# A change to a kernel

A Trainium2 kernel in raw Bass. Each change is traced through the code before it is run; then its result is given, and at the end why.

## The inputs

From the reference program:

~~~python
D_MODEL = 1024
BATCH = 1
SEQ = 512
DEPTH = 2
HEAD_DIM = 64
A_HEADS = 8
A_KV_HEADS = 2
B_GROUPS = ((128, 1), (512, 4), (2048, 16))
B_HEADS_PER_GROUP = 4
B_HEADS = len(B_GROUPS) * B_HEADS_PER_GROUP
GRID_W = 64
ROPE_THETA = 10000.0
Q_BLOCK = 128
N_EXPERTS = 16
N_GROUPS = 4
EXPERTS_PER_GROUP = N_EXPERTS // N_GROUPS
TOP_K = 2
D_EXPERT = 256
LN_EPS = 1e-5
RMS_EPS = 1e-6
DN_ALPHA = (2.0 * DEPTH) ** 0.25
DN_BETA = (8.0 * DEPTH) ** -0.25
A_Q = A_HEADS * HEAD_DIM
A_KV = A_KV_HEADS * HEAD_DIM
B_W = B_HEADS * HEAD_DIM
B_OUT = B_HEADS_PER_GROUP * HEAD_DIM
N_IN = A_Q + 2 * A_KV + 3 * B_W + 2 * D_MODEL
IN_SPLITS = (A_Q, A_Q + A_KV, A_Q + 2 * A_KV, A_Q + 2 * A_KV + B_W,
             A_Q + 2 * A_KV + 2 * B_W, A_Q + 2 * A_KV + 3 * B_W)
EPS = 1e-6
D_FF = 4 * D_MODEL
N_EVEN = (DEPTH + 1) // 2
N_ODD = DEPTH // 2
CHUNK = 128
BLOCK_Q = 128
REL_BUCKETS = 32
REL_MAX_DIST = 128
N_BIAS_HEADS = 8
SSD_D_INNER = D_MODEL
SSD_HEAD_DIM = 64
SSD_GROUPS = 4
def setup_inputs(seed=0):
    out = dict(first_inputs(seed))
    for name, value in second_inputs(seed + 1).items():
        if name != "x":
            out[name + "_2"] = value
    return out
def setup_inputs(seed=0):
    import zlib
    import numpy as np
    out = dict(_drawn_inputs(seed))
    spreads = {}
    factors = {'b_ada': 3.191,
     'q_norm_g': 8.0,
     'k_norm_g': 21.918,
     'router_bias': 2.669,
     'e_conv_b_2': 5.899,
     'e_D_2': 16.072,
     'o_sinks_2': 8.0}
    for name, (base, spread) in spreads.items():
        noise = np.random.default_rng([zlib.crc32(name.encode()), seed]).standard_normal(out[name].shape)
        drawn = base * np.exp(spread * noise) if base else spread * noise
        out[name] = jnp.asarray(drawn.astype(out[name].dtype))
    for name, factor in factors.items():
        out[name] = (out[name] * factor).astype(out[name].dtype)
    return out
~~~

## The kernel

This version passes the check below. Parts that the changes do not touch are left out, as marked.

~~~python
import itertools
import math
from contextlib import ExitStack, contextmanager
import numpy as np
import concourse.bass as bass
from concourse import mybir
F32 = mybir.dt.float32
F32R = mybir.dt.float32r
ALU = mybir.AluOpType
ACT = mybir.ActivationFunctionType
AX = mybir.AxisListType.X
P = 128
S = 512
NT = S // P
D = 1024
# ... lines 16 to 32 left out
SSD_HEADS, SSD_GROUPS, SSD_STATE = 16, 4, 128
# ... lines 34 to 37 left out
def fresh(name):
    return f"{name}_{next(_serial)}"
# ... lines 40 to 47 left out
def stage(nc, names):
    nc.reset_free_semaphores(sorted(nc.free_semaphores))
    with ExitStack() as c:
        sems = [c.enter_context(nc.semaphore(fresh(n))) for n in names.split()]
        with nc.Block() as block:
            yield (block, *sems)
        nums = sorted(s.num for s in sems)
        assert nums == list(range(nums[0], nums[-1] + 1))
        nc.multi_engine_barrier(nc.engines, sems_to_clear=range(nums[0], nums[-1] + 1))
def bcast(ap, axis, n):
    u = ap.unsqueeze(axis)
    return u.to_broadcast([n if i == axis else d for i, d in enumerate(u.shape)])
def chain(pe, out, lhs, rhs, ks, first=True, last=True):
    for i, k in enumerate(ks):
        mm = pe.matmul(out, lhs(k), rhs(k), start=first and i == 0, stop=last and i == len(ks) - 1)
# ... lines 63 to 70 left out
def warm_up(k, pe, bank, n=12):
    for _ in range(n):
        pe.matmul(k.ps[:, bank, 0:P], k.ident[:], k.ident[:], start=True, stop=True)
class Weights:
    NAMES = "half0_landed half1_landed high_done low_done half_read"
# ... lines 76 to 172 left out
        self.nc, self.A, self.K = nc, A, K
        sb = lambda n, s: c.enter_context(nc.sbuf_tensor(fresh(n), s, F32))
# ... lines 175 to 180 left out
        self.ps = c.enter_context(nc.psum_tensor("ps", [P, 8, 512], F32))
        self.sums = nc.dram_tensor("mod_sums", [2, P, 32 * P], F32, kind="Internal").ap()
# ... lines 183 to 198 left out
        raw = lambda i, a, b: self.ring[:, i, 0:a * b].rearrange("p (k n) -> p k n", k=a)
# ... lines 200 to 202 left out
def split_products(pe, W, u, i, outs, weight, other, ks, weight_left, first=True, last=True):
# ... lines 204 to 212 left out
def feature_unit(k, pe, W, hT, u, b, before=None):
    for i in range(2):
        if before is not None:
            before(i)
        wv = [W.part(a, i, KD, 256) for a in range(2)]
        split_products(pe, W, u, i, [k.ps[:, 4 * b + 2 * i + m, :] for m in range(2)], lambda a, m, q: wv[a][:, q, m * P:(m + 1) * P],
                       lambda a, m, q: hT[a][:, q, :], range(KD), True).then_inc(W.read, 1)
def token_unit(k, pe, W, hT, u, b, n, kt=KD, before=None):
# ... lines 221 to 227 left out
def start_up(k, x_source, w, b):
    nc, A = k.nc, k.A
    with ExitStack() as c:
        craw = c.enter_context(nc.sbuf_tensor(fresh("craw"), [P, 2, KD], F32))
        slots = c.enter_context(nc.sbuf_tensor(fresh("first_slots"), [P, 4, KD, 512], F32))
        acc = c.enter_context(nc.sbuf_tensor(fresh("first_acc"), [P, 4, 512], F32))
        H = 8
# ... lines 235 to 297 left out
class SideColumns:
    NAMES = "cols0_landed cols1_landed cols_sum cols_step"
    COUNT = 12
    def __init__(self, k, c, sems, which, width):
        self.k, self.which, self.width = k, which, width
        self.landed, (self.sum, self.step) = sems[0:2], sems[2:4]
        self.slots = c.enter_context(k.nc.sbuf_tensor(fresh("cols_slots"), [P, 2, KD, width], F32))
        self.acc = c.enter_context(k.nc.sbuf_tensor(fresh("cols_acc"), [P, self.COUNT * width], F32))
# ... lines 306 to 311 left out
        V, slot, acc, cond = self.k.nc.vector, self.slots[:, i], self.acc[:, bass.ds(at, self.width)], self.k.cond[:, self.which, :]
# ... lines 313 to 319 left out
    NAMES = ("row_landed rows_made row_out tile_done y_out half_sq y_sum y_root x_added x_sq x_root in_made turned high_out low_out "
             "gate_out hand_step")
    def __init__(self, k, c, sems, y, out, xn, junk, sums=None, gains=None, rows=None, whole=False, late_rows=None):
        sb = lambda name, s: c.enter_context(k.nc.sbuf_tensor(fresh(name), s, F32))
        self.k, self.y, self.out, self.xn, self.junk, self.sums, self.gains, self.whole = k, y, out, xn, junk, sums, gains, whole
# ... lines 325 to 334 left out
        ps = self.k.ps
# ... lines 336 to 359 left out
        for r, bank in zip((4, 5), self.gate_banks()):
# ... lines 361 to 418 left out
        V, y, x = self.k.nc.vector, self.y[:, t, :], self.k.x[:, t, :]
# ... lines 420 to 424 left out
        V, xn = self.k.nc.vector, self.xn[:, t % 2, :]
# ... lines 426 to 513 left out
    link = Link(dve, hand.step)
    link.n = hand.started
# ... lines 516 to 556 left out
    NAMES = "start_done gated sq_made ms_made rooted y_made turned high_out low_out head_step"
    def __init__(self, k, c, sems, src, out, nh, before=None, after=None, column=None, row=None, squares=None):
        sb = lambda name, s: c.enter_context(k.nc.sbuf_tensor(fresh(name), s, F32))
        self.k, self.src, self.out, self.nh, self.before, self.after, self.column, self.row = k, src, out, nh, before, after, column, row
# ... lines 561 to 564 left out
        self.link = None
# ... lines 566 to 570 left out
        self.link = Link(dve, self.step)
# ... lines 572 to 591 left out
    def scaled(self, dve, t):
        V, y, m = self.k.nc.vector, self.src[:, t, :], self.ms[:, t, :]
        dve.wait_ge(self.rooted, t + 1)
        self.link(V.reciprocal(m, m))
        if self.row is not None:
            V.scalar_tensor_tensor(y, y, m, self.row, ALU.mult, ALU.mult).then_inc(self.y_made, 1)
            return
        ins = V.tensor_tensor(self.per_head(y), self.per_head(y), bcast(m, 2, D // self.nh), ALU.mult)
        if self.after is not None:
            self.link(ins)
            ins = V.tensor_tensor(y, y, self.after[:, t, :], ALU.mult)
        ins.then_inc(self.y_made, 1)
# ... lines 604 to 622 left out
        V, cols = self.k.nc.vector, slice(t * P, (t + 1) * P)
# ... lines 624 to 634 left out
        W = Weights(k, sems[0:5])
        out = pair_of(nc, c, "normedT", [P, KD, S])
        H = Heads(k, c, sems[5:15], out=out, **heads)
# ... lines 638 to 747 left out
        W = Weights(k, sems[0:5])
# ... lines 749 to 804 left out
class SidePieces:
    NAMES = "piece0_landed piece1_landed piece2_landed piece3_landed sum0_stored sum1_stored piece_used piece_step"
    WIDTH, ROWS = 512, 2
    EACH = KD // ROWS
    def __init__(self, k, c, sems, which, src, dst, slots=4):
        self.n = slots
        self.k, self.which, self.src, self.dst = k, which, src, dst
        self.landed, self.stored, (self.used, self.step) = sems[0:4], sems[4:6], sems[6:8]
        self.slots = c.enter_context(k.nc.sbuf_tensor(fresh("pieces"), [P, self.n, self.ROWS, self.WIDTH], F32))
        self.acc = c.enter_context(k.nc.sbuf_tensor(fresh("piece_sums"), [P, 2, self.WIDTH], F32))
# ... lines 815 to 824 left out
        V, (s, r) = self.k.nc.vector, divmod(j, self.EACH)
        slot, acc, cond = self.slots[:, j % self.n], self.acc[:, s % 2, :], self.k.cond[:, self.which(s), :]
# ... lines 827 to 846 left out
    NAMES = "b_landed sums_landed ones_done b_done sum_done mod_done"
    def __init__(self, k, c, sems, sums, b, n, out, plus_one, gains, acc=None, banks=(6, 7)):
        sb = lambda n_, s: c.enter_context(k.nc.sbuf_tensor(fresh(n_), s, F32))
        self.k, self.sums, self.b, self.n, self.out, self.plus_one, self.gains = k, sums, b, n, out, plus_one, gains
        self.b_landed, self.landed, self.ones_done, self.b_done, self.sum_done, self.mod_done = sems
        self.acc = sb("sums", [P, n, P]) if acc is None else acc
        self.raw, self.ones, self.bcol = sb("braw", [n + 16, P]), sb("ones_m", [P, 1]), sb("bcol", [P, n + 16])
# ... lines 854 to 878 left out
        V, k, n, nr, bcol, out = self.k.nc.vector, self.k, self.n, self.nr, self.bcol, self.out
# ... lines 880 to 889 left out
    NAMES = "router_landed w_split"
    def __init__(self, k, c):
        sb = lambda n, s, t=F32: c.enter_context(k.nc.sbuf_tensor(fresh(n), s, t))
        self.k = k
        self.wr, self.wp = sb("wr", [P, KD, N_EXP]), pair_of(k.nc, c, "wr", [P, KD, N_EXP])
        self.rb, self.before = sb("rb", [P, N_EXP]), sb("before_sb", [P, 4, 4])
        self.steps, self.first_of, self.tri = sb("steps", [P, STEPS]), sb("first_of", [P, N_EXP, N_EXP]), sb("tri_sb", [P, P])
# ... lines 897 to 907 left out
        V = self.k.nc.vector
# ... lines 909 to 916 left out
def norm_to_hT(k, out, rms, eps, scale, shift, affine=None, store=None, src=None, mod=None, router=None, ahead=None, reload=None):
# ... lines 918 to 922 left out
        sb = lambda n, s: c.enter_context(nc.sbuf_tensor(fresh(n), s, F32))
        xn = k.ring[:].rearrange("p b n -> p (b n)").rearrange("p (t d) -> p t d", t=NT)
        ex, st, mv = sb("less_high", [P, 4, S]), sb("stats", [P, NT, 2, 6]), sb("mv", [P, NT, 2])
# ... lines 926 to 1108 left out
        sb = lambda n, s: c.enter_context(nc.sbuf_tensor(fresh(n), s, F32))
# ... lines 1110 to 1113 left out
        cs = sb("cs", [P, 2, NT, 32])
# ... lines 1115 to 1118 left out
        W = Weights(k, sems[0:5])
# ... lines 1120 to 1267 left out
    back = k.scratch[0:S * 256]
# ... lines 1269 to 1284 left out
def attention(k, units, loads=(), space=None, late=(), ahead=None):
    nc = k.nc
    with ExitStack() as c:
        sb = lambda n, s: c.enter_context(nc.sbuf_tensor(fresh(n), s, F32))
        idle = k.ring[:].rearrange("p b n -> p (b n)").rearrange("p (a n) -> p a n", a=8) if space is None else space
        pr, sc, pT = idle[:, 0:4], idle[:, 4:6], idle[:, 6:8]
        bank = (0, 1, 6, 7)
# ... lines 1292 to 1295 left out
        block, s_ready, max_done, exp_done, t_ready, t_out, o_ready, o_out, step, moved = c.enter_context(
            stage(nc, "s_ready max_done exp_done t_ready t_out o_ready o_out step moved"))
        N = len(units)
        n_moved = 16 * sum(len(pairs) for pairs in loads)
        first_bias = next((i for i, u in enumerate(units) if u.get("bias") is not None), N)
        W = lambda u: units[u]["k"].shape[-1]
# ... lines 1302 to 1400 left out
def branches(k, w_in, wa, wb, wo, hT, T, tail_of, sums, b, g1, g2, w_side):
# ... lines 1402 to 1406 left out
    with ExitStack() as c:
# ... lines 1408 to 1411 left out
        ones = sb("ones_b", [P, P])
        M, f, t1 = sb("Mx", [P, 16]), sb("fg", [P, 3, 16]), sb("t1c", [P, 16])
# ... lines 1414 to 1642 left out
def moe(k, l, hT, wg, wu, wd, grow, router):
    nc = k.nc
    G = N_EXP // EPG
    U = BlockUnits()
    with ExitStack() as c:
        sb = lambda n, s, t=F32: c.enter_context(nc.sbuf_tensor(fresh(n), s, t))
        rb, before, first_of, tri = router.rb, router.before, router.first_of, router.tri
        more_rows, overflow, first_row, to_overflow = (router.steps[:, a:b] for a, b in ((0, 3), (3, 10), (10, 26), (26, 42)))
        ones, ident_r = sb("ones_r", [P, P]), sb("ident_r", [P, P], F32R)
# ... lines 1652 to 1670 left out
        raw = lambda s: raw_sep[:, U.slot(s), :] if U.slot(s) < 2 else k.ring[:, U.slot(s) - 2, :]
# ... lines 1672 to 1981 left out
def first_layer(k, l, last_store):
    nc, A = k.nc, k.A
    kp = lambda ap: ap.rearrange("l (k p) n -> l p k n", p=P)[l]
    sums, next_sums = k.sums[0], k.sums[1]
    WIDE = SidePieces.WIDTH
    with ExitStack() as c:
        sb = lambda n, s: c.enter_context(nc.sbuf_tensor(fresh(n), s, F32))
        g1, g2 = sb("g1row", [P, D]), sb("g2row", [P, D])
        with ExitStack() as m:
            hT = pair_of(nc, m, "hT", [P, KD, S])
            T = {"qa": m.enter_context(nc.sbuf_tensor(fresh("qa"), [P, NT, 512], F32))}
            with ExitStack() as q:
# ... lines 1994 to 2004 left out
                with ExitStack() as b:
                    band, cls = (b.enter_context(nc.sbuf_tensor(fresh(n), s, F32)) for n, s in (("band", [P, 3, BG, 256]), ("cls", [P, 2, BG, P])))
# ... lines 2007 to 2034 left out
def dilated_units(T, band, cls):
    units = []
    for t in range(NT):
        for h in range(BG):
            p0, u = 64 * (h % 2), T["U0"][:, t, h, :]
            units.append(dict(q=T["q0T"][p0:p0 + 64, h // 2, t * P:(t + 1) * P],
                              k=T["k0T"][p0:p0 + 64, h // 2, t * P:t * P + 256],
                              bias=band[:, 0 if t == 0 else 2 if t == NT - 1 else 1, h, :],
                              v=[T["v0"][:, t + j, h * HD:(h + 1) * HD] for j in range(2)],
                              out=u[:, 0:HD], l=u[:, HD:HD + 1], m=u[:, HD + 1:HD + 2]))
            for g in range(2):
                u = T[f"U{g + 1}"][:, t, h, :]
                i = 2 * g + h // 2
                units.append(dict(q=T["qcT"][p0:p0 + 64, i, t * P:(t + 1) * P], k=T["kcT"][p0:p0 + 64, i, t * P:(t + 1) * P],
                                  bias=cls[:, g, h, :], v=[T["vc"][:, t, (4 * g + h) * HD:(4 * g + h + 1) * HD]],
# ... lines 2050 to 2056 left out
def project(k, w, hT, plan, loads=(), side_of=None, slots=3, ahead=None):
    nc = k.nc
    N = len(plan)
    with ExitStack() as c:
# ... lines 2061 to 2129 left out
        def _(dve):
            dve.nop().then_inc(W.low, 2)
            def move_out(u):
                _c, n, major, f, dst = plan[u]
                if f == "silu" or major == "few":
                    if u:
                        dve.wait_ge(free_dve, u)
                    dve.nop().then_inc(free_dve, 1)
# ... lines 2138 to 2142 left out
                last.then_inc(free_dve, 1)
# ... lines 2144 to 2152 left out
            dve.wait_ge(free_dve, N)
def conv_projection(k, w, hT, xbc, z, T, side_of, ahead):
    nc, A = k.nc, k.A
    plan = [(3072, SSD_HEADS, "few")] + [(1024 + 512 * s, 512, "xbc") for s in range(4)] + [(512 * s, 512, "z") for s in range(2)]
    U = len(plan)
    until = (2, 4, 6, 8, 10, 11, 12)
# ... lines 2159 to 2167 stand in the diff
        tile = lambda u, m: 4 * (u - 1) + m
        @block.sync
        def _(sp):
            def weights(u, i):
                c0, n, kind = plan[u]
                if kind == "xbc":
                    W.load(sp, u, i, [(W.raw(i, KD, 256), w[:, :, c0 + 256 * i:c0 + 256 * (i + 1)])])
                else:
                    W.load(sp, u, i, [(W.raw(i, KD // 2, n), w[:, 4 * i:4 * i + 4, c0:c0 + n])])
# ... lines 2177 to 2182 stand in the diff
                side.load(sp, j)
            for u in range(U):
                if 1 <= u < U - 1:
                    weights(u + 1, 0)
                    weights(u + 1, 1)
                for j in pieces[u]:
# ... lines 2189 to 2194 stand in the diff
            def small_ones(i):
                if i == 0:
                    return
                pe.wait_ge(free_act, 1)
                for t in range(NT):
# ... lines 2200 to 2205 stand in the diff
                        mm = pe.transpose(k.ps[:, bank + q - q0, t * P:(t + 1) * P], xbc[:, q, 3 + t * P:3 + (t + 1) * P], k.ident[:])
                    mm.then_inc(t_done, 1)
            def first_tiles(i):
                if i:
                    pe.wait_ge(free_act, 5)
                    pe.wait_ge(free_dve, 4)
                    pe.wait_ge(silu_done, 4)
                    token_major(0, 0)
            def second_tiles(i):
                if i:
                    pe.wait_ge(free_act, 6)
                    pe.wait_ge(silu_done, 8)
                    token_major(4, 4)
            W.start_read(pe)
            for i in range(2):
                wv = [W.part(a, i, KD // 2, SSD_HEADS) for a in range(2)]
                split_products(pe, W, 0, i, [k.ps[0:SSD_HEADS, 0, :]], lambda a, m, q: wv[a][:, q - 4 * i, :],
                               lambda a, m, q: hT[a][:, q, :], range(4 * i, 4 * i + 4), True, first=i == 0, last=i == 1).then_inc(W.read, 1)
            feature_unit(k, pe, W, hT, 1, 1, before=small_ones)
            pe.wait_ge(dt_out, 1)
            pe.wait_ge(taps_out, 2)
            feature_unit(k, pe, W, hT, 2, 0)
# ... lines 2228 to 2234 stand in the diff
            pe.wait_ge(t_out, 4)
            token_unit(k, pe, W, hT, 6, 0, 512, before=second_tiles)
            pe.wait_ge(t_out, 8)
            pe.wait_ge(silu_done, 12)
            token_major(4, 8)
        @block.scalar
        def _(act):
            def tap(q):
                if q >= 3:
                    act.wait_ge(silu_done, q - 2)
                nc.scalar.activation(cv[:, q % 3, :], xbc[:, q, 0:S], ACT.Identity, scale=taps[:, q:q + 1], bias=taps[:, 64 + q:65 + q]).then_inc(first_tap, 1)
            def silu(q):
                act.wait_ge(conv_done, q + 1)
                nc.scalar.activation(xbc[:, q, 3:3 + S], cv[:, q % 3, :], ACT.Silu).then_inc(silu_done, 1)
            def token_major(bank, q0):
                for q in range(q0, q0 + 4):
                    act.wait_ge(t_done, q + 1)
                    dst = T["xh"][:, :, q * P:(q + 1) * P] if q < 8 else T["Bt"][:, :, q - 8, :]
                    nc.scalar.copy(dst, k.ps[:, bank + q - q0, :].rearrange("p (t n) -> p t n", t=NT)).then_inc(t_out, 1)
            def move_out(u):
# ... lines 2255 to 2264 left out
                last.then_inc(free_act, 1)
            W.split_high(act, 0, 0, 16, words(0))
            W.split_high(act, 0, 1, 16, words(0))
            for u in range(1, U + 1):
                conv = 1 <= u - 2 <= 4
                if u < U:
                    W.split_high(act, u, 0, 16 * u + 16)
# ... lines 2272 to 2281 stand in the diff
                    act.wait_ge(free_dve, u - 2)
                    for m in range(3):
                        tap(tile(u - 2, m))
# ... lines 2285 to 2289 left out
                if conv:
                    tap(tile(u - 2, 3))
                    for m in (2, 3):
# ... lines 2293 to 2298 stand in the diff
        @block.vector
        def _(dve):
            link = Link(dve, step)
# ... lines 2302 to 2307 stand in the diff
                    last = V.tensor_copy(xbc[:, tile(u, m), 3:3 + S], k.ps[:, 4 * (u % 2) + m, :])
                last.then_inc(free_dve, 1)
            def convolve(q):
                dve.wait_ge(first_tap, q + 1)
                o = cv[:, q % 3, :]
                for j in (1, 2):
                    link(V.scalar_tensor_tensor(o, xbc[:, q, j:j + S], taps[:, 16 * j + q:16 * j + q + 1], o, ALU.mult, ALU.add))
                V.scalar_tensor_tensor(o, xbc[:, q, 3:3 + S], taps[:, 48 + q:49 + q], o, ALU.mult, ALU.add).then_inc(conv_done, 1)
            for u in range(U):
# ... lines 2317 to 2325 left out
                        convolve(tile(u - 2, m))
                for j in pieces[u]:
                    side.work(dve, j)
# ... lines 2329 to 2334 stand in the diff
        hid = pair_of(nc, c, "hid", [P, KD, S])
        ex = c.enter_context(nc.sbuf_tensor(fresh("hid_exact"), [P, 4, S], F32))
        block, *sems, free_dve, hid_done, stored, step = c.enter_context(
            stage(nc, f"{Weights.NAMES} {Handover.NAMES}" + (f" {SideColumns.NAMES}" if side_of is not None else "") + " free_dve hid_done stored step"))
        W = Weights(k, sems[0:5])
# ... lines 2340 to 2344 left out
        hand = Handover(k, c, sems[5:22], y, hT if side is not None else None, xn, junk, side.acc[:] if side is not None else None, gains)
# ... lines 2346 to 2388 left out
        def _(pe):
            pe.nop().then_inc(W.read, 2)
            with pe.Fori(0, C - 1) as ch:
                for j in range(4):
# ... lines 2393 to 2395 left out
                    else:
                        token_unit(k, pe, W, hid, 4 * ch + j, j % 2, 512,
                                   before=(lambda i: pe.wait_ge(hid_done, 8 * ch + 4 * i + 4)) if j == 2 else None)
# ... lines 2399 to 2416 left out
        def _(dve):
# ... lines 2418 to 2437 left out
            with dve.Fori(0, C - 1) as ch:
# ... lines 2439 to 2443 left out
                for b in range(2):
# ... lines 2445 to 2450 left out
                    dve.nop().then_inc(free_dve, 1)
# ... lines 2452 to 2455 left out
            for t in range(NT):
                yv = y[:, t, 0:512]
                V.tensor_tensor(yv, yv, k.ps[:, t, :], ALU.add).then_inc(hand.y_out, 1)
            hand_over_on_vector(k, dve, hand)
def bias_loads(k, bias, a):
    out = []
    for h in range(8):
        at = BIAS_AT + h * P * BIAS_W + P - 1
        out.append((bias[:, h, :], k.scratch[at:at + P * (BIAS_W - 1)].rearrange("(p n) -> p n", n=BIAS_W - 1)[:, a:512]))
# ... lines 2465 to 2634 stand in the diff
    with ExitStack() as c:
        sb = lambda n, s: c.enter_context(nc.sbuf_tensor(fresh(n), s, F32))
        lr = sb("lr", [P, 4, 64])
# ... lines 2638 to 2640 left out
        idle = sb("attention_space", [P, 2, 4, 512])
        sc, pr = idle[:, :, 0:2, :], idle[:, :, 2:4, :]
        pT = sb("dpT", [P, 2, 512])
        mx, nm, ls = sb("dmx", [P, 2, 2]), sb("dnm", [P, 2, 2]), sb("dls", [P, 2, 2])
        block, in_landed, ld_done, ld_exp, s_ready, max_done, exp_done, p_ready, t_ready, t_out, o_ready, o_out, step = c.enter_context(
# ... lines 2646 to 2650 left out
        def _(sp):
            sp.dma_start(lr[:], bcast(lam, 0, P)).then_inc(in_landed, 16)
            sp.wait_ge(in_landed, 16)
# ... lines 2654 to 2684 left out
        def _(act):
            act.wait_ge(ld_done, 1)
            nc.scalar.activation(ld[:], ld[:], ACT.Exp).then_inc(ld_exp, 1)
            for i in range(N + 2):
                if i < N:
# ... lines 2690 to 2692 left out
                    for m in range(2):
                        last = nc.scalar.activation(pr[:, i % 2, m, 0:W(i)], sc[:, i % 2, m, 0:W(i)], ACT.Exp,
                                                    bias=nm[:, i % 2, m:m + 1], accum_out=ls[:, i % 2, m:m + 1])
# ... lines 2696 to 2743 left out
def even_mixer(k, h, hT, y, side_of, mod, next_weights):
# ... lines 2745 to 2747 left out
    with ExitStack() as m:
# ... lines 2749 to 2751 left out
        with ExitStack() as c:
# ... lines 2753 to 2757 left out
            bias = sb("bias", [P, 8, 512])
            column = (dn[:], A["e_diff_norm_2"][0].rearrange("(p one) -> p one", one=1))
            wd = wo[:, KD:2 * KD, :]
            project(k, w, hT, plan, loads=bias_loads(k, bias, 0) + [column], side_of=side_of(0, 3), slots=2, ahead=k.ahead_n)
            diff_attention(k, qT, kT, v, bias, A["e_lambda_2"][0], lam_init, yd, dn[:], k.first_halves(wd, 0), k.next_ahead())
        norm_projection(k, wd, y, True, dict(src=yd, nh=8, column=dn[:, 0:1]), k.ahead_n, k.first_halves(w, 3072, SSD_HEADS))
    with ExitStack() as c:
        sb = lambda n, s: c.enter_context(nc.sbuf_tensor(fresh(n), s, F32))
        T = {"xh": sb("xh", [P, NT, D]), "dt": sb("dt", [P, NT, SSD_HEADS])}
        z = sb("z", [P, NT, D])
        with ExitStack() as d:
# ... lines 2769 to 2774 stand in the diff
        hT = pair_of(nc, h, "hT", [P, KD, S], side="right")
        xh, zz = (ap[:].rearrange("p t d -> p (t d)") for ap in (T["xh"], z))
        def hand_of(c, sems):
            pairs = lambda ap: ap.rearrange("p (a d) -> p a d", a=2)
            return Handover(k, c, sems, y, hT, pairs(xh[:, 0:2 * D]), pairs(zz[:, 3 * D:4 * D]), zz[:, 0:3 * D], pairs(xh[:, 2 * D:4 * D]), late_rows=0), mod
        norm_projection(k, wo[:, 0:KD, :], y, False, dict(src=T["xh"], nh=1, before=z, row=A["e_ssd_norm_2"][0]), k.ahead_n, next_weights, hand_of)
    return hT
def retention(k, T, y, next_ahead, ahead):
    nc = k.nc
    H = RET_HEADS
    with ExitStack() as c:
# ... lines 2786 to 2788 left out
        state = sb("rstate", [P, H, RET_V])
        block, in_landed, front, s_done, back, y_out, st_done, step = c.enter_context(
# ... lines 2791 to 2848 left out
def retention_projection(k, w, hT, T, sqT, skv, kT, sw, sink, side_of, ahead):
# ... lines 2850 to 2856 left out
    with ExitStack() as c:
        sb = lambda n, s: c.enter_context(nc.sbuf_tensor(fresh(n), s, F32))
        cs, ta, tb = sb("cs2", [P, 2, NT, 64]), sb("turn_a", [P, H, 64]), sb("turn_b", [P, H, 64])
# ... lines 2860 to 2902 left out
        def _(pe):
# ... lines 2904 to 2908 left out
            def rotated(u, kind, bank, count):
                def before(i):
# ... lines 2911 to 3015 left out
def odd_mixer(k, h, hT, y, side_of, mod, next_weights):
# ... lines 3017 to 3019 left out
    with ExitStack() as m:
# ... lines 3021 to 3023 left out
        with ExitStack() as c:
            sc = lambda n, s: c.enter_context(nc.sbuf_tensor(fresh(n), s, F32))
# ... lines 3026 to 3034 left out
        with ExitStack() as c:
            sc = lambda n, s: c.enter_context(nc.sbuf_tensor(fresh(n), s, F32))
# ... lines 3037 to 3039 left out
            for a_head in range(8):
                p0, g = 64 * (a_head % 2), a_head // 4
                for t in range(NT):
                    a = max(0, t - 1)
                    units.append(dict(q=sqT[p0:p0 + 64, a_head // 2, t * P:(t + 1) * P], k=kT[p0:p0 + 64, g, a * P:(t + 1) * P],
                                      bias=sw[:, a_head, 0 if t else P:256], sink=sink[:, a_head:a_head + 1],
                                      v=[skv[:, j, P + HD * g:P + HD * (g + 1)] for j in range(a, t + 1)],
                                      out=so[:, t, a_head * HD:(a_head + 1) * HD]))
            sums, raw, gains = sc("mod_sums", [P, 3 * D]), sc("braw", [6, 512]), sc("gains", [P, 2, D])
# ... lines 3049 to 3122 left out
~~~

## The check

Each version is built for the chip and then run in the instruction-level simulator with its race detector on. The run must end, and the outputs must be finite and agree with the reference within bounds. A version can fail by a data race, a semaphore race, a deadlock, NaN or inf, wrong values, a read of memory that it has not written, or a refusal by the build. The simulator fills memory that was never written with NaN and refuses most reads of bytes that still belong to an earlier tile.

## Change 1, to the kernel above

~~~diff
--- before.py
+++ after.py
@@ -2159,9 +2159,15 @@
     pieces = [range(a, b) for a, b in zip((0,) + until, until)]
     with ExitStack() as c:
         sb = lambda n, s: c.enter_context(nc.sbuf_tensor(fresh(n), s, F32))
-        raw, taps, cv = z[0:80, 1, 0:P], sb("cw", [P, 80]), sb("cv", [P, 3, S])
-        block, *sems, free_act, free_dve, in_landed, small_t, dt_out, taps_out, first_tap, conv_done, silu_done, t_done, t_out, step = c.enter_context(
-            stage(nc, f"{Weights.NAMES} {SidePieces.NAMES} free_act free_dve in_landed small_t dt_out taps_out first_tap conv_done silu_done t_done t_out step"))
+        raw, taps, cv = z[0:80, 1, 0:P], sb("cw", [P, 80]), T["xh"][:, 0:3, S:2 * S]
+        H = SSD_HEADS
+        par, tri, ones, dt = T["par"], T["tri"], sb("ones", [P, P]), T["dt"]
+        log_decay, nacs, eacs, dte, etot = (T[n] for n in ("log_decay", "nacs", "eacs", "dte", "etot"))
+        e, zs, z2, acc, cs = (sb(n, [P, NT, H]) for n in ("e_sp", "z_sp", "z2_sp", "acc_sp", "cs_ss"))
+        (block, *sems, free_act, free_dve, in_landed, par_landed, small_t, dt_out, taps_out, first_tap, conv_done, silu_done, t_done, t_out,
+         ones_done, dt_in, exp1, a_done, sums, sums_out, exp2, step) = c.enter_context(
+            stage(nc, f"{Weights.NAMES} {SidePieces.NAMES} free_act free_dve in_landed par_landed small_t dt_out taps_out first_tap conv_done silu_done "
+                      "t_done t_out ones_done dt_in exp1 a_done sums sums_out exp2 step"))
         W = Weights(k, sems[0:5])
         side = SidePieces(k, c, sems[5:], lambda s: 1, *side_of[1:], slots=2)
         words = lambda u: KD // 2 * plan[u][1]
@@ -2177,6 +2183,9 @@
             W.came_ahead(sp, ahead)
             sp.dma_start(raw[0:64, :], A["e_conv_w_2"].rearrange("e j (q p) -> (e j q) p", p=P)).then_inc(in_landed, 16)
             sp.dma_start(raw[64:80, :], A["e_conv_b_2"].rearrange("e (q p) -> (e q) p", p=P)).then_inc(in_landed, 16)
+            for i, n in enumerate(("e_dt_bias_2", "e_A_log_2", "e_D_2")):
+                sp.dma_start(par[:, i, :], bcast(A[n][0], 0, P)).then_inc(par_landed, 16)
+            sp.dma_start(tri[:], k.K["causal"]).then_inc(par_landed, 16)
             weights(1, 0)
             weights(1, 1)
             for j in range(side.n):
@@ -2189,6 +2198,7 @@
                     if j + side.n < 12:
                         side.load(sp, j + side.n)
             sp.wait_ge(in_landed, 32)
+            sp.wait_ge(par_landed, 64)
             side.end(sp, 3)
         @block.tensor
         def _(pe):
@@ -2200,6 +2210,17 @@
                     pe.transpose(k.ps[:, 1, t * SSD_HEADS:(t + 1) * SSD_HEADS], T["dtT"][:, t * P:(t + 1) * P], k.ident[0:SSD_HEADS, 0:SSD_HEADS])
                 pe.wait_ge(in_landed, 32)
                 pe.transpose(k.ps[:, 2, 0:80], raw[:], k.ident[0:80, 0:80]).then_inc(small_t, 1)
+            def running_sums(i):
+                if i == 0:
+                    return
+                pe.wait_ge(free_act, 3)
+                pe.wait_ge(free_dve, 2)
+                pe.wait_ge(ones_done, 1)
+                pe.wait_ge(a_done, 1)
+                for ch in range(NT):
+                    pe.matmul(k.ps[:, 0, ch * H:(ch + 1) * H], tri[:, 0, :], log_decay[:, ch, :], start=True, stop=True)
+                    mm = pe.matmul(k.ps[:, 1, ch * H:(ch + 1) * H], ones[:], log_decay[:, ch, :], start=True, stop=True)
+                mm.then_inc(sums, 1)
             def token_major(bank, q0):
                 for q in range(q0, q0 + 4):
                     for t in range(NT):
@@ -2228,7 +2249,9 @@
             for u in (3, 4):
                 pe.wait_ge(free_act, u - 1)
                 pe.wait_ge(free_dve, u - 2)
-                feature_unit(k, pe, W, hT, u, u % 2)
+                if u == 4:
+                    pe.wait_ge(sums_out, 1)
+                feature_unit(k, pe, W, hT, u, u % 2, before=running_sums if u == 3 else None)
             pe.wait_ge(free_act, 4)
             pe.wait_ge(free_dve, 3)
             token_unit(k, pe, W, hT, 5, 1, 512, before=first_tiles)
@@ -2272,10 +2295,20 @@
                 if u == 6:
                     token_major(0, 0)
                 if u == 7:
+                    act.wait_ge(silu_done, 16)
                     token_major(4, 4)
                 if u == 2:
                     act.wait_ge(small_t, 1)
-                    nc.scalar.copy(T["dt"][:], k.ps[:, 1, 0:NT * SSD_HEADS].rearrange("p (t h) -> p t h", t=NT)).then_inc(dt_out, 1)
+                    nc.scalar.copy(dt[:], k.ps[:, 1, 0:NT * SSD_HEADS].rearrange("p (t h) -> p t h", t=NT)).then_inc(dt_out, 1)
+                    act.wait_ge(par_landed, 64)
+                    nc.scalar.activation(par[:, 1, :], par[:, 1, :], ACT.Exp).then_inc(exp1, 1)
+                    act.wait_ge(dt_in, 1)
+                    nc.scalar.activation(e[:], e[:], ACT.Exp, scale=-1.0).then_inc(exp1, 1)
+                if u == 5:
+                    act.wait_ge(sums_out, 1)
+                    nc.scalar.activation(eacs[:], eacs[:], ACT.Exp)
+                    nc.scalar.activation(dte[:], dte[:], ACT.Exp)
+                    nc.scalar.activation(etot[:], etot[:], ACT.Exp).then_inc(exp2, 1)
                 if conv:
                     act.wait_ge(taps_out, 2)
                     act.wait_ge(free_act, u - 1)
@@ -2293,6 +2326,7 @@
                         silu(tile(u - 2, m))
             token_major(4, 8)
             act.wait_ge(dt_out, 1)
+            act.wait_ge(exp2, 1)
             act.wait_ge(free_act, U)
             act.wait_ge(silu_done, 16)
             act.wait_ge(t_out, 12)
@@ -2302,6 +2336,34 @@
             V = nc.vector
             dve.nop().then_inc(W.low, 2)
             V.memset(xbc[:, :, 0:3], 0.0).then_inc(taps_out, 1)
+            V.memset(ones[:], 1.0).then_inc(ones_done, 1)
+            def step_sizes():
+                dve.wait_ge(dt_out, 1)
+                dve.wait_ge(par_landed, 64)
+                link(V.tensor_tensor(dt[:], dt[:], bcast(par[:, 0, :], 1, NT), ALU.add))
+                V.scalar_tensor_tensor(e[:], dt[:], -1.0, dt[:], ALU.mult, ALU.max).then_inc(dt_in, 1)
+            def decays():
+                dve.wait_ge(exp1, 2)
+                link(V.tensor_scalar(zs[:], e[:], 2.0, None, ALU.add))
+                link(V.reciprocal(zs[:], zs[:]))
+                link(V.tensor_tensor(zs[:], zs[:], e[:], ALU.mult))
+                link(V.tensor_tensor(z2[:], zs[:], zs[:], ALU.mult))
+                link(V.tensor_scalar(acc[:], z2[:], 1.0 / 19, None, ALU.mult))
+                for n in range(8, 0, -1):
+                    link(V.scalar_tensor_tensor(acc[:], acc[:], 1.0 / (2 * n + 1), z2[:], ALU.add, ALU.mult))
+                link(V.scalar_tensor_tensor(acc[:], acc[:], 1.0, zs[:], ALU.add, ALU.mult))
+                link(V.tensor_scalar(dt[:], dt[:], 0.0, None, ALU.max))
+                link(V.scalar_tensor_tensor(dt[:], acc[:], 2.0, dt[:], ALU.mult, ALU.add))
+                link(V.tensor_tensor(log_decay[:], dt[:], bcast(par[:, 1, :], 1, NT), ALU.mult))
+                V.tensor_scalar(log_decay[:], log_decay[:], -1.0, None, ALU.mult).then_inc(a_done, 1)
+            def sums_to_factors():
+                dve.wait_ge(sums, 1)
+                acs, tot = (k.ps[:, b, 0:NT * H].rearrange("p (t h) -> p t h", t=NT) for b in (0, 1))
+                link(V.tensor_copy(cs[:], acs))
+                link(V.tensor_copy(etot[:], tot))
+                V.tensor_scalar(nacs[:], cs[:], -1.0, None, ALU.mult)
+                V.tensor_copy(eacs[:], cs[:])
+                V.tensor_tensor(dte[:], etot[:], cs[:], ALU.subtract).then_inc(sums_out, 1)
             def move_out(u):
                 W.done(dve, u, 1)
                 for m in (2, 3):
@@ -2329,6 +2391,11 @@
                 if u == 1:
                     dve.wait_ge(small_t, 1)
                     V.tensor_copy(taps[:], k.ps[:, 2, 0:80]).then_inc(taps_out, 1)
+                    step_sizes()
+                if u == 2:
+                    decays()
+                if u == 3:
+                    sums_to_factors()
 def mlp(k, w1, w2, hT, y, ahead, side_of=None, mod=None, next_ahead=None, store=None):
     nc = k.nc
     with ExitStack() as c:
@@ -2465,170 +2532,145 @@
     return out
 def ssd(k, xbc, T, next_ahead, ahead):
     nc = k.nc
-    A = k.A
     H, G, R = SSD_HEADS, SSD_GROUPS, SSD_HEADS // SSD_GROUPS
     with ExitStack() as c:
         sb = lambda n, s: c.enter_context(nc.sbuf_tensor(fresh(n), s, F32))
-        par = sb("par", [P, 3, H])
-        tri = sb("tri", [P, 2, P])
-        ones = sb("ones", [P, P])
-        dt = T["dt"]
-        e, z, z2, acc = (sb(n, [P, NT, H]) for n in ("e_sp", "z_sp", "z2_sp", "acc_sp"))
-        a, nacs, eacs, dte, etot, cs = (sb(n, [P, NT, H]) for n in ("a_ss", "nacs", "eacs", "dte", "etot", "cs_ss"))
-        X = sb("Xdt", [P, NT, H, 64])
-        Xd = sb("Xdec", [P, 2, R * 64])
+        par, tri, X, dt = T["par"], T["tri"], sb("Xdt", [P, NT, D]), T["dt"]
+        log_decay, nacs, eacs, dte, etot = (T[n] for n in ("log_decay", "nacs", "eacs", "dte", "etot"))
+        Xd = sb("Xdec", [P, 3, R * 64])
         idle = sb("ssd_space", [P, 4 * D])
-        seg, M = (idle[:, i * 2 * R * P:(i + 1) * 2 * R * P].rearrange("p (b r n) -> p b r n", b=2, r=R) for i in range(2))
+        seg, M = (idle[:, i * 3 * R * P:(i + 1) * 3 * R * P].rearrange("p (b r n) -> p b r n", b=3, r=R) for i in range(2))
         state = sb("state", [P, G, R * 64])
         yt = sb("yt", [P, 2, R * 64])
-        (block, in_landed, dt_in, exp1, a_done, sums, sums_out, exp2, front, seg_done, dec_done, m_done, back, y_out,
-         xd_done, st_done, x_used, skip_done, step) = c.enter_context(stage(
-            nc, "in_landed dt_in exp1 a_done sums sums_out exp2 front seg_done dec_done m_done back y_out xd_done st_done x_used skip_done step"))
+        (block, front, seg_done, dec_done, m_done, back, y_out, x_made, xd_done, aged, st_done, skip_done, step) = c.enter_context(stage(
+            nc, "front seg_done dec_done m_done back y_out x_made xd_done aged st_done skip_done step"))
         units = [(ch, g) for ch in range(NT) for g in range(G)]
         N = len(units)
         BT = lambda ch, g: xbc[:, 8 + g, 3 + ch * P:3 + (ch + 1) * P]
         CT = lambda ch, g: xbc[:, 12 + g, 3 + ch * P:3 + (ch + 1) * P]
+        cb = lambda i: k.ps[:, 0, (i % 4) * P:(i % 4 + 1) * P]
         xh = T["xh"][:].rearrange("p t (h d) -> p t h d", d=64)
+        Xh = X[:].rearrange("p t (h d) -> p t h d", d=64)
+        by_head = lambda ap: ap.rearrange("p (r d) -> p r d", r=R)
         @block.sync
         def _(sp):
-            for i, n in enumerate(("e_dt_bias_2", "e_A_log_2", "e_D_2")):
-                sp.dma_start(par[:, i, :], bcast(A[n][0], 0, P)).then_inc(in_landed, 16)
-            sp.dma_start(tri[:], k.K["causal"]).then_inc(in_landed, 16)
-            sp.wait_ge(in_landed, 64)
             k.load_ahead(sp, next_ahead)
         @block.gpsimd
         def _(pool):
-            pool.wait_ge(in_landed, 64)
-            for ch in range(NT):
-                pool.wait_ge(x_used, ch + 1)
-                nc.gpsimd.tensor_tensor(xh[:, ch], xh[:, ch], bcast(par[:, 2, :], 2, 64), ALU.mult).then_inc(skip_done, 1)
+            V = nc.gpsimd
+            def decayed(i):
+                ch, g = units[i]
+                hs = slice(g * R, (g + 1) * R)
+                pool.wait_ge(x_made, ch + 1)
+                if i >= 3:
+                    pool.wait_ge(back, i - 2)
+                V.tensor_tensor(by_head(Xd[:, i % 3, :]), Xh[:, ch, hs], bcast(dte[:, ch, hs], 2, 64), ALU.mult).then_inc(xd_done, 1)
+            def skip(ch):
+                V.tensor_tensor(xh[:, ch], xh[:, ch], bcast(par[:, 2, :], 2, 64), ALU.mult).then_inc(skip_done, 1)
+            def scaled(ch):
+                V.tensor_tensor(Xh[:, ch], xh[:, ch], bcast(dt[:, ch, :], 2, 64), ALU.mult).then_inc(x_made, 1)
+            pool.wait_ge(x_made, 1)
+            decayed(0)
+            skip(0)
+            decayed(1)
+            decayed(2)
+            scaled(1)
+            for v in range(N):
+                ch, g = units[v]
+                if ch:
+                    pool.wait_ge(back, v + 1)
+                    pool.wait_ge(st_done, v - G + 1)
+                    st = by_head(state[:, g, :])
+                    V.tensor_tensor(st, st, bcast(etot[:, ch, g * R:(g + 1) * R], 2, 64), ALU.mult).then_inc(aged, 1)
+                if v + 3 < N:
+                    decayed(v + 3)
+                if g == 1 and ch + 1 < NT:
+                    pool.wait_ge(x_made, ch + 2)
+                    skip(ch + 1)
+                if g == 2 and ch + 2 < NT:
+                    scaled(ch + 2)
             pool.wait_ge(skip_done, NT)
         @block.scalar
         def _(act):
-            act.wait_ge(in_landed, 64)
-            nc.scalar.activation(par[:, 1, :], par[:, 1, :], ACT.Exp).then_inc(exp1, 1)
-            act.wait_ge(dt_in, 1)
-            nc.scalar.activation(e[:], e[:], ACT.Exp, scale=-1.0).then_inc(exp1, 1)
-            act.wait_ge(sums_out, 1)
-            nc.scalar.activation(eacs[:], eacs[:], ACT.Exp)
-            nc.scalar.activation(dte[:], dte[:], ACT.Exp)
-            nc.scalar.activation(etot[:], etot[:], ACT.Exp).then_inc(exp2, 1)
             for i, (ch, g) in enumerate(units):
                 act.wait_ge(seg_done, i + 1)
                 for r in range(R):
                     h = g * R + r
-                    last = nc.scalar.activation(seg[:, i % 2, r, :], seg[:, i % 2, r, :], ACT.Exp, bias=nacs[:, ch, h:h + 1])
+                    last = nc.scalar.activation(seg[:, i % 3, r, :], seg[:, i % 3, r, :], ACT.Exp, bias=nacs[:, ch, h:h + 1])
                 last.then_inc(dec_done, 1)
                 if i == N // 2:
                     round_ahead(k, act, ahead)
             act.wait_ge(dec_done, N)
         @block.tensor
         def _(pe):
-            pe.wait_ge(a_done, 1)
-            for ch in range(NT):
-                pe.matmul(k.ps[:, 0, ch * H:(ch + 1) * H], tri[:, 0, :], a[:, ch, :], start=True, stop=True)
-                mm = pe.matmul(k.ps[:, 1, ch * H:(ch + 1) * H], ones[:], a[:, ch, :], start=True, stop=True)
-            mm.then_inc(sums, 1)
-            pe.wait_ge(sums_out, 1)
-            warm_up(k, pe, 7, 26)
-            for v in range(-1, N):
-                if v + 1 < N:
-                    i = v + 1
+            for v in range(-2, N):
+                if v + 2 < N:
+                    i = v + 2
                     ch, g = units[i]
-                    if i >= 2:
-                        pe.wait_ge(m_done, i - 1)
-                    pe.matmul(k.ps[:, i % 2, 0:P], BT(ch, g), CT(ch, g), start=True, stop=True)
+                    if i >= 3:
+                        pe.wait_ge(seg_done, i - 2)
+                    if i >= 4:
+                        pe.wait_ge(m_done, i - 3)
+                    pe.matmul(cb(i), BT(ch, g), CT(ch, g), start=True, stop=True)
                     for r in range(R):
                         h = g * R + r
-                        mm = pe.matmul(k.ps[:, 2 + i % 2, r * P:(r + 1) * P], a[:, ch, h:h + 1].to_broadcast([P, P]), tri[:, 0, :],
+                        mm = pe.matmul(k.ps[:, 1 + i % 3, r * P:(r + 1) * P], log_decay[:, ch, h:h + 1].to_broadcast([P, P]), tri[:, 0, :],
                                        start=True, stop=True)
                     mm.then_inc(front, 1)
                 if v >= 0:
                     ch, g = units[v]
                     pe.wait_ge(m_done, v + 1)
+                    pe.wait_ge(x_made, ch + 1)
                     pe.wait_ge(xd_done, v + 1)
                     if v >= 2:
                         pe.wait_ge(y_out, v - 1)
                     if v >= G:
                         pe.wait_ge(st_done, v - G + 1)
                     for r in range(R):
-                        pe.matmul(k.ps[:, 4 + v % 2, r * 64:(r + 1) * 64], M[:, v % 2, r, :], X[:, ch, g * R + r, :], start=True, stop=True)
+                        pe.matmul(k.ps[:, 4 + v % 2, r * 64:(r + 1) * 64], M[:, v % 3, r, :], Xh[:, ch, g * R + r, :], start=True, stop=True)
                     if ch:
                         pe.matmul(k.ps[:, 4 + v % 2, 256:512], CT(ch, g), state[:, g, :], start=True, stop=True)
-                    pe.matmul(k.ps[:, 6 + v % 2, 0:256], T["Bt"][:, ch, g, :], Xd[:, v % 2, :], start=True, stop=True).then_inc(back, 1)
+                    pe.matmul(k.ps[:, 6 + v % 2, 0:256], T["Bt"][:, ch, g, :], Xd[:, v % 3, :], start=True, stop=True).then_inc(back, 1)
         @block.vector
         def _(dve):
             link = Link(dve, step)
             V = nc.vector
-            link(V.memset(ones[:], 1.0))
-            dve.wait_ge(in_landed, 64)
-            link(V.tensor_tensor(dt[:], dt[:], bcast(par[:, 0, :], 1, NT), ALU.add))
-            link(V.scalar_tensor_tensor(e[:], dt[:], -1.0, dt[:], ALU.mult, ALU.max))
-            dve.nop().then_inc(dt_in, 1)
-            dve.wait_ge(exp1, 2)
-            link(V.tensor_scalar(z[:], e[:], 2.0, None, ALU.add))
-            link(V.reciprocal(z[:], z[:]))
-            link(V.tensor_tensor(z[:], z[:], e[:], ALU.mult))
-            link(V.tensor_tensor(z2[:], z[:], z[:], ALU.mult))
-            link(V.tensor_scalar(acc[:], z2[:], 1.0 / 19, None, ALU.mult))
-            for n in range(8, 0, -1):
-                link(V.scalar_tensor_tensor(acc[:], acc[:], 1.0 / (2 * n + 1), z2[:], ALU.add, ALU.mult))
-            link(V.scalar_tensor_tensor(acc[:], acc[:], 1.0, z[:], ALU.add, ALU.mult))
-            link(V.tensor_scalar(dt[:], dt[:], 0.0, None, ALU.max))
-            link(V.scalar_tensor_tensor(dt[:], acc[:], 2.0, dt[:], ALU.mult, ALU.add))
-            link(V.tensor_tensor(a[:], dt[:], bcast(par[:, 1, :], 1, NT), ALU.mult))
-            V.tensor_scalar(a[:], a[:], -1.0, None, ALU.mult).then_inc(a_done, 1)
-            for ch in range(NT):
-                V.tensor_tensor(X[:, ch], xh[:, ch], bcast(dt[:, ch, :], 2, 64), ALU.mult).then_inc(x_used, 1)
-            dve.wait_ge(x_used, NT)
-            dve.wait_ge(sums, 1)
-            acs, tot = (k.ps[:, b, 0:NT * H].rearrange("p (t h) -> p t h", t=NT) for b in (0, 1))
-            link(V.tensor_copy(cs[:], acs))
-            link(V.tensor_scalar(nacs[:], cs[:], -1.0, None, ALU.mult))
-            link(V.tensor_copy(eacs[:], cs[:]))
-            link(V.tensor_copy(etot[:], tot))
-            link(V.tensor_tensor(dte[:], etot[:], cs[:], ALU.subtract))
-            dve.nop().then_inc(sums_out, 1)
-            dve.wait_ge(exp2, 1)
-            for j in range(-1, N + 1):
-                if j + 1 < N:
-                    i = j + 1
-                    ch, g = units[i]
-                    hs = slice(g * R, (g + 1) * R)
-                    dve.wait_ge(front, i + 1)
-                    if i >= 2:
-                        dve.wait_ge(m_done, i - 1)
-                    V.tensor_tensor(seg[:, i % 2], k.ps[:, 2 + i % 2, :].rearrange("p (r l) -> p r l", r=R), bcast(tri[:, 1, :], 1, R),
-                                    ALU.add).then_inc(seg_done, 1)
+            V.tensor_tensor(Xh[:, 0], xh[:, 0], bcast(dt[:, 0, :], 2, 64), ALU.mult).then_inc(x_made, 1)
+            for j in range(-2, N + 1):
                 if 0 <= j < N:
                     dve.wait_ge(dec_done, j + 1)
-                    if j >= 2:
-                        dve.wait_ge(back, j - 1)
-                    V.tensor_tensor(M[:, j % 2], seg[:, j % 2], bcast(k.ps[:, j % 2, 0:P], 1, R), ALU.mult).then_inc(m_done, 1)
-                if j + 1 < N:
-                    if i >= 2:
-                        dve.wait_ge(back, i - 1)
-                    V.tensor_tensor(Xd[:, i % 2, :].rearrange("p (r d) -> p r d", r=R), X[:, ch, hs], bcast(dte[:, ch, hs], 2, 64),
-                                    ALU.mult).then_inc(xd_done, 1)
+                    if j >= 3:
+                        dve.wait_ge(back, j - 2)
+                    V.tensor_tensor(M[:, j % 3], seg[:, j % 3], bcast(cb(j), 1, R), ALU.mult).then_inc(m_done, 1)
+                if j + 2 < N:
+                    i = j + 2
+                    dve.wait_ge(front, i + 1)
+                    if i >= 3:
+                        dve.wait_ge(m_done, i - 2)
+                    V.tensor_tensor(seg[:, i % 3], k.ps[:, 1 + i % 3, :].rearrange("p (r l) -> p r l", r=R), bcast(tri[:, 1, :], 1, R),
+                                    ALU.add).then_inc(seg_done, 1)
                 if j >= 1:
                     v = j - 1
                     ch, g = units[v]
                     hs = slice(g * R, (g + 1) * R)
                     dve.wait_ge(back, v + 1)
                     dve.wait_ge(skip_done, ch + 1)
-                    y = yt[:, v % 2, :].rearrange("p (r d) -> p r d", r=R)
-                    diag = k.ps[:, 4 + v % 2, 0:256].rearrange("p (r d) -> p r d", r=R)
+                    y = by_head(yt[:, v % 2, :])
+                    diag = by_head(k.ps[:, 4 + v % 2, 0:256])
+                    if ch:
+                        off = by_head(k.ps[:, 4 + v % 2, 256:512])
+                        V.tensor_tensor(y, off, bcast(eacs[:, ch, hs], 2, 64), ALU.mult).then_inc(step, 1)
+                        link.n += 1
                     link(V.tensor_tensor(xh[:, ch, hs], xh[:, ch, hs], diag, ALU.add))
                     if ch:
-                        off = k.ps[:, 4 + v % 2, 256:512].rearrange("p (r d) -> p r d", r=R)
-                        link(V.tensor_tensor(y, off, bcast(eacs[:, ch, hs], 2, 64), ALU.mult))
-                        link(V.tensor_tensor(xh[:, ch, hs], xh[:, ch, hs], y, ALU.add))
-                        st = state[:, g, :].rearrange("p (r d) -> p r d", r=R)
-                        link(V.tensor_tensor(st, st, bcast(etot[:, ch, hs], 2, 64), ALU.mult))
+                        V.tensor_tensor(xh[:, ch, hs], xh[:, ch, hs], y, ALU.add).then_inc(step, 1)
+                        link.n += 1
+                        dve.wait_ge(aged, v - G + 1)
                         V.tensor_tensor(state[:, g, :], state[:, g, :], k.ps[:, 6 + v % 2, 0:256], ALU.add).then_inc(st_done, 1)
                     else:
                         V.tensor_copy(state[:, g, :], k.ps[:, 6 + v % 2, 0:256]).then_inc(st_done, 1)
                     dve.wait_ge(st_done, v + 1)
+                    dve.wait_ge(step, link.n)
                     dve.nop().then_inc(y_out, 1)
 def diff_attention(k, qT, kT, v, bias, lam, lam_init, y, dn, next_ahead, ahead):
     nc = k.nc
@@ -2769,6 +2811,9 @@
             xbc = d.enter_context(nc.sbuf_tensor(fresh("xbcT"), [P, 16, S + 3], F32))
             T["dtT"] = z[0:SSD_HEADS, 0, 0:S]
             T["Bt"] = d.enter_context(nc.sbuf_tensor(fresh("B_tok"), [P, NT, SSD_GROUPS, P], F32))
+            sd = lambda n, s: d.enter_context(nc.sbuf_tensor(fresh(n), s, F32))
+            T.update({n: sd(n, [P, NT, SSD_HEADS]) for n in ("log_decay", "nacs", "eacs", "dte", "etot")})
+            T.update(par=sd("par", [P, 3, SSD_HEADS]), tri=sd("tri", [P, 2, P]))
             conv_projection(k, w, hT, xbc, z, T, side_of(3, 3), k.next_ahead())
             h.close()
             ssd(k, xbc, T, k.first_halves(wo, 0), k.next_ahead())
~~~

### Trace

1. Hunks in order.
- `conv_projection` head: `cv` now aliases `T["xh"][:, 0:3, S:2*S]`; new tiles `ones`, `e`, `zs`, `z2`, `acc`, `cs`; eight new semaphores.
- Sync loads `par`, `tri` on `par_landed` (64).
- PE `running_sums` writes banks 0 and 1 inside unit 3; unit 4 waits `sums_out`.
- ACT: `silu_done` 16 before `token_major(4, 4)`; Exps at u = 2 and u = 5.
- DVE: `step_sizes`, `decays`, `sums_to_factors` at u = 1, 2, 3.
- `ssd`: `seg`, `M`, `Xd` get three slots; `cb(i)` takes four column ranges of bank 0; decay products use banks 1 to 3; GpSimd takes `decayed`, `skip`, `scaled` and the state ageing.
- `even_mixer` allocates `log_decay`, `nacs`, `eacs`, `dte`, `etot`, `par`, `tri`.

2. The `cv` alias. ACT `token_major(0, 0)` (q = 0..3) writes `xh` columns 0 to 511, outside `cv`. `token_major(4, 4)` (q = 4..7) writes columns 512 to 1023, over `cv`. The last reader of `cv` is `silu(15)`, and the new `act.wait_ge(silu_done, 16)` precedes the copies. Unit 4 is convolved at u = 6, so all 16 silus are issued before u = 7 and the wait can be met.

3. `running_sums` against earlier users of banks 0 and 1. Unit 2 writes banks 0 to 3. `free_act` 3 counts the move-outs of units 0, 1, 2, and `free_dve` 2 those of units 1, 2, consistent with `free_act, u - 1` and `free_dve, u - 2` in the loop. Unit 3 itself writes banks 4 to 7. Unit 4 overwrites banks 0 to 3 only after `sums_out`, which sits on the last DVE instruction, behind two linked copies that read the banks. Ordered.

4. Can the new chain lock? DVE at u = 1 waits `dt_out`, which ACT gives at u = 2 after `split_high(act, 2, 0)`. ACT then waits `dt_in`, which `step_sizes` gives at the end of DVE's u = 1. DVE `decays` waits `exp1` 2, already issued by ACT at u = 2. PE waits `a_done` before unit 3's second half; DVE reaches `sums_to_factors` after that. The lines with DVE's low splits and ACT's second split are left out; the printed waits form no cycle.

5. Same-engine order in the new DVE code. `sums_to_factors` links `cs` and `etot` before their readers. `nacs` and `eacs` carry no increment of their own; ACT reads `eacs` after `sums_out`, set by the later instruction of the same in-order queue. `dt` is written in place only through `link`. ACT's Exp of `par[:, 1, :]` is read by DVE after `exp1` 2.

6. SBUF slots in `ssd`. `idle` has 4096 columns; `seg` takes 0:1536 and `M` 1536:3072. `seg[:, i % 3]` is rewritten after `m_done, i - 2`, so `M(i - 3)` has read it. `M[:, j % 3]` and `Xd[:, i % 3]` are rewritten after `back` covers unit i − 3. For i = 15: slot 0, `back` 13, unit 12. All closed.

7. GpSimd counts. `x_made` is raised by DVE (chunk 0) and by `scaled(1..3)`. GpSimd waits `x_made, 1` before any of its own increments, so value 1 is always DVE's. `skip(ch + 1)` follows `x_made, ch + 2`, so `scaled` has read `xh` first. `aged` counts v − 3 for v ≥ 4, matching `dve.wait_ge(aged, v - G + 1)`. At v = 4 ageing waits `back` 5 (PE has read `state`) and `st_done` 1. At v = 15 it waits `back` 16 and `st_done` 12. `decayed(v + 3)` needs only `back, v + 1`, so PE's `xd_done` is always reachable. No GpSimd operand is in PSUM.

8. Banks 1 to 3. PE writes bank `1 + i % 3` after `seg_done, i - 2`, so the read of unit i − 3 is complete. Banks 4 to 7 keep `y_out, v - 1`, and `y_out` now follows `dve.wait_ge(step, link.n)`. Both hold.

9. Bank 0: can PE write while DVE reads? Before the change `CB` alternated between banks 0 and 1 with `m_done, i - 1`, so writer and reader never shared a bank. Now `cb(i) = k.ps[:, 0, (i % 4) * P:(i % 4 + 1) * P]`, all 128 partitions of one bank. PE's program order is: front 0, front 1, front 2, back 0, front 3, back 1, front 4, and so on. Back v waits `m_done, v + 1`. So front i is issued after `M(i - 3)` is complete, and nothing says where `M(i - 2)` and `M(i - 1)` stand.

10. By hand. Front 2 (v = 0) has no wait at all, since i < 3; it writes bank 0 columns 256:384. `M(0)` on DVE waits only `dec_done` 1, which follows `seg(0)` and front 0; it reads columns 0:128. Neither waits on the other through semaphores, though front 2 will usually be finished first.
Front 3 follows back 0 (`m_done` 1) and waits `seg_done` 1; it writes columns 384:512. DVE at j = 0 issues `M(0)`, then `seg(2)` after `front` 3, which covers fronts 0 to 2. At j = 1 it issues `M(1)` after `dec_done` 2 only, reading columns 128:256; `front` 4 is awaited only afterwards. So `M(1)` and front 3 are unordered, and both are released shortly after `M(0)` completes.
Middle trip, i = 9: PE writes slot 1 after `m_done` 7; DVE's `M(7)` reads slot 3 having seen only `front` 9 (fronts 0 to 8). Last, i = 15: PE writes slot 3 while `M(13)` may read slot 1.

11. The bytes differ, and `m_done, i - 3` protects each column range. The Trainium skill, "PSUM — Partial Sum Buffer", states that two engines on the same bank and quadrant at once collide even at disjoint columns, and that guarding must go by bank and quadrant, not by address. The PE write and the DVE read cover all four quadrants of bank 0. This is a bank conflict on every trip from i = 2 to 15.

12. Remaining places. `start=True` clears written-bits only, and every `cb` matmul overwrites, so data in the other ranges survives. Each DVE instruction has one PSUM input. `cv` frees 6 KiB, `Xd` grows by 1 KiB, the small tiles add about 4 KiB; the total cannot be formed from the printed lines.

13. Weighing. The `conv_projection` changes close on the printed lines, with part of the ACT and DVE loops unseen. The one fault followed through is the unordered PE write and DVE read of PSUM bank 0 in `ssd`, missing from the semaphore order on every schedule. The forecast is a data race by bank conflict.

Verdict before the run: it fails with a data race (chance of passing: 17 in 100).

### Result

The version failed with a data race.

~~~text
PsumBankConflict: PSUM bank conflict (core 0): DVE READ(ps) and the earlier PE WRITE(ps) both use PSUM bank 0, partitions 0-31, and nothing orders them: the earlier instruction is PE instruction #8220 and engine DVE is only synchronized with PE instructions through #8219.
Prior Instruction I-13309 :  PE Matmult out=[dt.float32@ps_set+256:[[4096, 128], [1, 128]]] in=[dt.float32@xbcT_398_set+7213:[[8240, 128], [1, 128]], dt.float32@xbcT_398_set+5153:[[8240, 128], [1, 128]]] start_tensor_calc=True stop_tensor_calc=True tile_size=(128, 128) tile_position=(0, 0) 
Current Instruction I-13578 : DVE TensorTensor wait:S[dec_done_456]>=1 out=[dt.float32@ssd_space_451_set+1536:[[4096, 128], [1, 512]]] in=[dt.float32@ssd_space_451_set:[[4096, 128], [1, 512]], dt.float32@ps_set:[[4096, 128], [0, 4], [1, 128]]] op=AluOpType.mult  update:S[m_done_457]++1
~~~

## Trying a fix

Steps 9 to 11 found it. PE #8220, `I-13309`, writes `ps+256`, front 2's `cb(2)`; DVE `I-13578` is `M(0)`, with only `dec_done` 1. The line `pe.wait_ge(m_done, i - 3)` guards columns; bank 0 needs `M(i - 2)` complete before front i.

~~~diff
--- before.py
+++ after.py
@@ -2610,6 +2610,6 @@
                     if i >= 3:
                         pe.wait_ge(seg_done, i - 2)
-                    if i >= 4:
-                        pe.wait_ge(m_done, i - 3)
+                    if i >= 2:
+                        pe.wait_ge(m_done, i - 1)
                     pe.matmul(cb(i), BT(ch, g), CT(ch, g), start=True, stop=True)
                     for r in range(R):
~~~

Front i now starts after `M(i - 2)`. DVE awaits `front` i + 1 for `seg(i)` before `M(i - 1)`, so that read follows front i. Both directions are ordered. `M(i - 2)` needs only fronts through i − 1 and `back` i − 4, so no cycle appears. Front 2 can go once `M(0)` completes. No space is added. The main risk is a later fault hidden by this early stop, or in unprinted lines. Chance of passing: 86 in 100.

The patched version passed the check.

The pass confirms that waiting for `M(i - 2)` before front i suffices in the simulator; the patched version was not run on a chip. The fault is cured. The three slots stay, but decay products in banks 1 to 3 now wait too. The forecast's "needs only fronts through i − 1 and `back` i − 4" is false: DVE has first passed `dve.wait_ge(back, v + 1)` for unit i − 4, so `back` i − 3, and also the waits for `skip_done` and, from chunk 1 on, `aged` of that unit. None of these needs a back part later than unit i − 4, which PE has already issued, so no cycle follows.

## Why change 1 failed

The rule, given by the message and by the Trainium skill, "PSUM — Partial Sum Buffer", is that two engines must be ordered per bank and quadrant, even at disjoint columns. Before the change two alternating banks and `m_done, i - 1` supplied that order. A chip would be harmed when the accesses overlap: the page states a collision error and wrong reads (not run).

The trace in hindsight. The forecast was right, and by the real cause. Step 9 was false in one point: `M(i - 1)` is ordered after front i, because DVE issues it behind `seg(i)`, which passes `dve.wait_ge(front, i + 1)`. Only `M(i - 2)` is unordered against front i, so one wait on PE was enough. Step 10 put more weight on front 3 against `M(1)`; the message reports front 2 against `M(0)`, the pair that step 10 expected to be apart in time. The check asks whether anything orders the two, not whether they overlap. Step 7 was false in saying that `decayed(v + 3)` needs only `back, v + 1`: it also waits for `x_made`, and from chunk 1 on it stands in the queue behind the ageing's `st_done, v - G + 1`. Both are met by earlier work, so its conclusion holds. Steps 3, 4 and 12 rested on left-out lines or an unformed space total. The patched version keeps `conv_projection` and the allocations unchanged, which settles the lock and space doubts for the simulator.

To carry over. When a deeper pipeline packs several slots into column ranges of one PSUM bank, check that each access is ordered against every other engine's accesses to the same bank and quadrant, not only against those to its own columns.
